# A change to a kernel

A Trainium2 kernel in raw Bass. Each change is traced through the code before it is run; then its result is given, and at the end why.

## The inputs

From the reference program:

~~~python
D_MODEL = 1024
BATCH = 1
SEQ = 1024
DEPTH = 2
HEAD_DIM = 64
N_MIXERS = 2
A_Q_HEADS = 16
A_KV_HEADS = 4
A_HALF_WINDOW = 128
B_GROUPS = ((128, 1), (512, 4), (2048, 16))
B_Q_HEADS = 8
B_KV_HEADS = 2
D_FF = -(-8 * D_MODEL // (3 * 256)) * 256
A_QKV = (A_Q_HEADS + 2 * A_KV_HEADS) * HEAD_DIM
B_QKV = len(B_GROUPS) * (B_Q_HEADS + 2 * B_KV_HEADS) * HEAD_DIM
A_OUT = A_Q_HEADS * HEAD_DIM
B_OUT = B_Q_HEADS * HEAD_DIM
N_A_LAYERS = (DEPTH + 1) // 2
N_B_LAYERS = DEPTH // 2
RMS_EPS = 1e-6
NEG = -1e30
DEPTH_2 = 1
MIX_WIDTH = D_MODEL
SSM_WIDTH = MIX_WIDTH // 2
CONV_WIDTH = MIX_WIDTH - SSM_WIDTH
SSM_GROUP = 16
SSM_N_GROUPS = SSM_WIDTH // SSM_GROUP
SSM_STATE = 64
CONV_HEAD_DIM = 64
CONV_N_HEADS = CONV_WIDTH // CONV_HEAD_DIM
CONV_K = 3
DT_MIN = 0.001
DT_MAX = 0.1
EPS = 1e-6
IN_COLS = 2 * SSM_WIDTH + 4 * CONV_WIDTH
_drawn_inputs = setup_inputs
def setup_inputs(seed=0):
    out = dict(first_inputs(seed))
    for name, value in second_inputs(seed + 1).items():
        if name != "x":
            out[name + "_2"] = value
    return out
def setup_inputs(seed=0):
    import zlib
    import numpy as np
    out = dict(_drawn_inputs(seed))
    spreads = {}
    factors = {'norm_mix': 4.277,
     'a_sink': 62.376,
     'norm_gain_2': 3.372,
     'ssm_a_re_2': 64.0,
     'ssm_a_im_2': 49.672,
     'ssm_log_dt_2': 51.712,
     'ssm_b_re_2': 64.0,
     'ssm_b_im_2': 64.0,
     'ssm_c_re_2': 64.0,
     'ssm_c_im_2': 64.0,
     'ssm_d_2': 3.426,
     'b_glu_2': 200.0,
     'final_norm_gain_2': 23.882}
    for name, (base, spread) in spreads.items():
        noise = np.random.default_rng([zlib.crc32(name.encode()), seed]).standard_normal(out[name].shape)
        drawn = base * np.exp(spread * noise) if base else spread * noise
        out[name] = jnp.asarray(drawn.astype(out[name].dtype))
    for name, factor in factors.items():
        out[name] = (out[name] * factor).astype(out[name].dtype)
    return out
~~~

## The kernel

This version passes the check below. Parts that the changes do not touch are left out, as marked.

~~~python
from contextlib import ExitStack
import concourse.bass as bass
import numpy as np
from concourse import mybir
F32 = mybir.dt.float32
F32R = mybir.dt.float32r
ALU = mybir.AluOpType
ACT = mybir.ActivationFunctionType
P = 128
D = 1024
S = 1024
KC = D // P
ST = S // P
HALF = 512
# ... lines 15 to 28 left out
class Unit:
    def __init__(self, layer, head, group, dil, chunks, first, pad, slope):
        self.layer, self.head, self.group, self.dil = layer, head, group, dil
        self.chunks = chunks
        self.first = first
# ... lines 34 to 109 left out
    use = Ledger()
# ... lines 111 to 197 left out
def two_blocks_kernel(nc, x, x_rows, c, ada_tiles, columns, ffn_w_in, ffn_w_out, a_tiles, a_w_out, a_sink,
# ... lines 199 to 203 left out
    with ctx:
        def sb(name, shape, dt=F32):
            return ctx.enter_context(nc.sbuf_tensor(name, shape, dt))
        def sem(name):
            return ctx.enter_context(nc.semaphore(name))
        with ExitStack() as parts:
            def part(name, shape):
                return parts.enter_context(nc.sbuf_tensor(name, shape, F32R))
# ... lines 212 to 240 left out
        psum = ctx.enter_context(nc.psum_tensor("psum", [P, 4096], F32))
        acc = [psum[:, 1024 * d:1024 * d + 1024] for d in range(4)]
# ... lines 243 to 251 left out
        for layer, (n_out, width, keys, vals) in enumerate(((8, 384, S, 8), (12, 256, S + P, 9))):
            o_, q_, k_, vt_, v_, s_, p_, b_, d_, e_ = places(
                n_out * S, 4 * S, 2 * keys, keys, 2 * vals * DH, 8 * width, 8 * width, 8 * width, width, 0 if layer == 0 else P)
# ... lines 255 to 308 left out
        bank = {"a": psum[:, 3072:3584], "b": psum[:, 3584:4096], "c": psum[:, 2048:2560], "e": psum[:, 2560:3072]}
# ... lines 310 to 395 left out
        scores_ready = sem("scores_ready")
        scores_read = sem("scores_read")
# ... lines 398 to 453 left out
        lag_used = sem("lag_used")
        gained_last = sem("gained_last")
        x_spilled = [sem(f"x_spilled{k}") for k in range(KC)]
        h2_ready = sem("h2_ready")
        var5_ready = sem("var5_ready")
        var_ready = sem("var_ready")
        tile_high = sem("tile_high")
        tile_split = sem("tile_split")
        u_step = sem("u_step")
        y_high_ready = sem("y_high_ready")
        y_split = sem("y_split")
        turned_high = sem("turned_high")
        turned_split = sem("turned_split")
        stored = sem("stored")
        block = ctx.enter_context(nc.Block())
        win_rows = [ffn_w_in[l].rearrange("(k p) n -> p k n", p=P) for l in range(2)]
        wout_rows = [ffn_w_out[l].rearrange("(f p) n -> p f n", p=P) for l in range(2)]
        wo_rows = [a_w_out[0].rearrange("(k p) n -> p k n", p=P), b_w_out[0].rearrange("(k p) n -> p k n", p=P)]
        x_columns = x_rows.rearrange("(k p) t -> p k t", p=P)
        in2_rows = w_in_2[0].rearrange("(k p) n -> p k n", p=P)
        glu_rows = w_glu_2[0].rearrange("(k p) n -> p k n", p=P)
        out2_rows = w_out_2[0].rearrange("(k p) n -> p k n", p=P)
        def acc_number(name):
            return ACC[name][:2]
        def product_number(f, s, name):
            return 7 * s + (147 * f + PRODUCTS.index(name) - 6)
        def operand_number(f, s, turn, name):
            return 7 * s + (151 * f + turn.index(name) - 2)
        def first_number(f, name):
            return 151 * f + FIRST_TURN.index(name) + 1
        def combined_number(f, s, name):
            return 4 * s + (84 * f + COMBINED.index(name) - 3)
        def kept_number(f, s, name):
            return 4 * s + (84 * f + KEPT.index(name) - 3)
        def added_number(f, s, name):
            return 4 * s + (84 * f + ADDED.index(name) - 3)
        def read_by(last):
            if last[0] == "downs":
                return down_done, KC * STEPS * (last[1] + 1)
            if last[0] == "product":
                return product_done, product_number(last[1], STEPS - 1, last[2])
            if last[0] in ("kv", "q0", "q1"):
                return proj_ready[1], bank_use(1, last[0] + "1", last[1]) + 1
            if last[0] == "u step":
                return u_step, last[1] + 1
            d, number = acc_number(last)
            return acc_ready[d], number
        def tile_parts(name):
            s = WTS[name][0]
            return wpair[s][:, 0:1024], w_low[s][:, 1024:2048], w_low[s][:, 0:1024]
        def first_place(what, half):
            at = S * ("kv", "q0", "q1").index(what) + HALF * half
            return psum[:, at:at + HALF]
        def squared(n, k):
            return last_squares[k] if n == 6 else hT[:, k, :]
        def split_at(t, last):
            u, n = t // 8, t % 8
            if u + 1 < last and n in (1, 4):
                return ("q0" if n == 1 else "q1"), u + 1
            if u + 2 < last and n == 7:
                return "kv", u + 2
            if u + 1 == last and n in (1, 2, 3) and n < (3 if u < 4 else 4):
                return "wo", int(u >= 4), n - 1
            return None
        def alone(t):
            return t // 8 in (3, 9)
        def s_place(t):
            lay = LAY[UNITS[t // 8].layer]
            if not alone(t):
                return lay["s"][:, t % 2]
# ... lines 524 to 531 stand in the diff
        def as_f32(ap):
            return ap.bitcast(F32)
        def half_of(ap, half, dil):
            return in_sequence(ap, dil)[:, :, HALF * half // dil:HALF * (half + 1) // dil]
        def by_dilation(ap, dil):
            return ap.rearrange("p (a r) -> p r a", r=dil)
        def in_sequence(ap, dil):
            return ap.rearrange("p (r a) -> p r a", r=dil)
        @block.sync
        def _(sp):
            def into(name):
                s, last, _ = WTS[name]
                if last:
                    done, number = read_by(last)
                    sp.wait_ge(done, number)
                return wpair[s], w_landed[s]
            def load(name, rows, k):
                w, landed = into(name)
                sp.dma_start(w[:, :].rearrange("p (k n) -> p k n", k=k), rows).then_inc(landed, 16)
            def load_tile(name, rows, k):
                w, landed = into(name)
                sp.dma_start(w[:, 0:1024].rearrange("p (k n) -> p k n", k=k), rows).then_inc(landed, 16)
            def load_mix(what, u):
                w, landed = into((what, u))
                tiles, first = (a_tiles, 0) if u < 4 else (b_tiles, 4)
                sp.dma_start(w[:, 0:1024], tiles[3 * (u - first) + ("kv", "q0", "q1").index(what)]).then_inc(landed, 16)
            def load_steps(f, following):
                lasts, _ = WTS[("ffn", f)]
                def part(name, s, ahead=0):
                    row, col = RAW.index(name) % 2, RAW.index(name) // 2
                    sp.dma_start(part_raw[name].rearrange("p (k n) -> p k n", k=4),
                                 win_rows[f][:, 4 * row:4 * row + 4, bass.ds(P * s + (FF * col + P * ahead), P)]).then_inc(part_landed[name], 16)
                def down(h, s):
                    sp.dma_start(down_raw[h].rearrange("p (f n) -> p f n", f=1),
                                 wout_rows[f][:, bass.ds(s, 1), HALF * h:HALF * h + HALF]).then_inc(down_landed[h], 16)
                def step(s, first=False, last=None):
                    if not last:
                        if not first:
                            sp.wait_ge(combined, combined_number(f, s, "S1"))
                            part("A21", s + 1)
                    if not first:
                        sp.wait_ge(down_done, 8 * s + (176 * f - 8))
                        down(1, s - 1)
                    if not last:
                        sp.wait_ge(product_done, product_number(f, s, "P1"))
                        part("A11", s, ahead=1)
                        sp.wait_ge(product_done, product_number(f, s, "P2"))
                        part("A12", s + 1)
                        if first:
                            sp.wait_ge(combined, combined_number(f, s, "S1"))
                            part("A21", s + 1)
                        sp.wait_ge(part_split, operand_number(f, s, OPERANDS, "A22"))
                        part("A22", s + 1)
                    if last:
                        last(0)
                    sp.wait_ge(down_done, 8 * s + (176 * f - 4))
                    down(0, s)
                    if last:
                        last(1)
                done, number = read_by(lasts[1])
                sp.wait_ge(done, number)
                for name in FIRST_TURN:
                    part(name, 0)
                done, number = read_by(lasts[0])
                sp.wait_ge(done, number)
                for h in range(2):
                    down(h, 0)
                for name in ("A21", "A22"):
                    sp.wait_ge(part_split, first_number(f, name))
                    part(name, 1)
# ... lines 602 to 695 left out
        def _(pool):
# ... lines 697 to 723 left out
            def bias_tables(u):
                a = UNITS[u]
                lay = LAY[a.layer]
                w = P * a.chunks
                src = lay["dist16"] if a.dil == 16 else lay["dist"]
                if u % 4 >= 2 or u >= 6:
                    pool.wait_ge(scores_read, 32 * (u - 1))
# ... lines 731 to 869 left out
            for j in range(TB):
                cmul(cpow[:, 0, :, j + 1, :], cpow[:, 1, :, j + 1, :], cpow[:, 0, :, j, :], cpow[:, 1, :, j, :], turns(a_r, GC), turns(a_i, GC), minus=True)
            nc.gpsimd.memset(phase[:, 0, :, 0:1], 1.0)
            after(nc.gpsimd.memset(phase[:, 1, :, 0:1], 0.0))
            for k in range(7):
                n = 2 ** k
                tr, ti = turn_r[:, 16 * k:16 * k + 16], turn_i[:, 16 * k:16 * k + 16]
                for at in range(0, n, 32):
                    m = min(32, n - at)
                    cmul(phase[:, 0, :, n + at:n + at + m], phase[:, 1, :, n + at:n + at + m],
                         phase[:, 0, :, at:at + m], phase[:, 1, :, at:at + m], turns(tr, m), turns(ti, m))
            nc.gpsimd.memset(lag_, 0.0).then_inc(powers_ready, 1)
            pool.wait_ge(powers_ready, 1)
            for half in range(2):
                pool.wait_ge(lag_ready, half + 1)
                for i in range(TB):
                    pool.dma_start(lag[GC * i:GC * i + GC, NP * half:NP * half + NP, GC * i:P],
                                   by_lag[half].rearrange("p g j h -> p g (j h)")[:, :, 0:P - GC * i]).then_inc(lag_landed, 16)
        @block.tensor
        def _(pe):
            def take(name):
                d, number, freed = ACC[name]
                if freed:
                    pe.wait_ge(acc_free[d], freed)
                return acc[d], acc_ready[d]
            def weights(name):
                s, _, landed = WTS[name]
                pe.wait_ge(w_landed[s], landed)
                return wpair[s]
            def dense(dst, chunks, w, src, first=True, last=True):
                for n, k in enumerate(chunks):
                    for t in range(2):
                        mm = nc.tensor.matmul(dst[:, HALF * t:HALF * t + HALF], w(k), src(k)[:, HALF * t:HALF * t + HALF],
                                              start=first and n == 0, stop=last and n == len(chunks) - 1)
                return mm
            def split_products(dst, chunks, high, low, src_high, src_low, wait=None, first=True, last=True, halves=range(2)):
                for n, k in enumerate(chunks):
                    if wait:
                        wait(k)
                    for w, srcs in ((high, (src_high, src_low)), (low, (src_high,))):
                        for m, src in enumerate(srcs):
                            for t in halves:
                                mm = nc.tensor.matmul(dst[:, HALF * t:HALF * t + HALF], w(k), src(k)[:, HALF * t:HALF * t + HALF],
                                                      start=first and n == 0 and w is high and m == 0,
                                                      stop=last and n == len(chunks) - 1 and w is low)
                return mm
            def spare_products(n, dst=psum[:, 3584:3840]):
                for _ in range(n):
                    nc.tensor.matmul(dst, ident[:, :], pick[:, 0:2, :], start=True, stop=True)
            def norm(n):
                dst, ready = take(("norm sum", n))
                spare_products(3 if n in (1, 3) else 8, psum[:, 0:256] if n == 2 else psum[:, 3584:3840])
                for t in range(ST):
                    if n in (1, 3) and t == 0:
                        pe.wait_ge(half_summed, 1 + n // 2)
                    if t == (ST // 2 if n in (1, 3) else 0):
                        pe.wait_ge(squares_summed, (KC - 1) * (norm_turn(n) + 1))
                    mm = nc.tensor.matmul(dst[:, t:t + 1], squared(n, 0)[:, P * t:P * t + P], ones[:, :], start=True, stop=True)
                mm.then_inc(ready, 1)
                if n == 6:
                    return
                dst, ready = take(("norm spread", n))
                spare_products(3)
                pe.wait_ge(rstd_ready, n + 1)
                for t in range(ST):
                    mm = nc.tensor.matmul(dst[:, P * t:P * t + P], rst[:, n, 4, t:t + 1].to_broadcast([P, P]), ident[:, :], start=True, stop=True)
                mm.then_inc(ready, 1)
                spare_products(8)
            def tile_of(name, k):
# ... lines 939 to 946 stand in the diff
                    if k == 0:
                        pe.wait_ge(proj_free[half], bank_use(half, use, u))
                    project_chunk(u, what, half, k, psum[:, HALF * half:HALF * half + HALF])
            def project_chunk(u, what, half, k, dst):
                high, low = tile_of((what, u), KC)
                rows = slice(HALF * half, HALF * half + HALF)
                nc.tensor.matmul(dst, high[:, k, :], hT_high[:, k, rows], start=k == 0, stop=False)
                nc.tensor.matmul(dst, high[:, k, :], h_low_mix[:, k, rows], start=False, stop=False)
                mm = nc.tensor.matmul(dst, low[:, k, :], hT_high[:, k, rows], start=False, stop=k == KC - 1)
                if k == KC - 1:
                    mm.then_inc(proj_ready[half], 1)
            def project_first(u):
                for k in range(KC):
                    if u == 0:
                        for n in range(k + 2 if k else 0, min(k + 3, KC)):
                            turn_x(n)
                    pe.wait_ge(h_ready, KC * 2 * UNITS[u].layer + k + 1)
                    for what in ("kv", "q0"):
                        for half in range(2):
                            project_chunk(u, what, half, k, first_place(what, half))
                for k in range(KC):
                    if k == 6:
                        turn_values(u)
                    for half in range(2):
                        project_chunk(u, "q1", half, k, first_place("q1", half))
            def turn_x(k):
                dst, ready = take(("xn", k))
                pe.wait_ge(scaled_ready, ST)
                for t in range(ST):
                    mm = nc.tensor.matmul(dst[:, P * t:P * t + P], x_start[:, t, P * k:P * k + P], scaled_ident[:, t, :], start=True, stop=True)
                mm.then_inc(ready, 1)
            def turn_values(u):
                lay = LAY[UNITS[u].layer]
                pe.wait_ge(proj_free[0], bank_use(0, "v", u))
                pe.wait_ge(proj_free[1], bank_use(1, "kv1", u) + (2 if u in (0, 4) else 1))
                if u == 4:
                    pe.wait_ge(pad_ready, 2)
                for n in range(UNITS[u].vtiles):
                    at = DH * n if n < ST else 3072
                    mm = nc.tensor.transpose(psum[:, at:at + DH], lay["vT"][0:DH, P * n:P * n + P], ident[0:DH, 0:DH])
                mm.then_inc(proj_ready[0], 1)
            def scores(t, pair):
                u, n = t // 8, t % 8
                a, lay = UNITS[u], LAY[UNITS[u].layer]
                if n == 0:
                    for half in range(2):
                        pe.wait_ge(proj_free[half], bank_use(half, f"q{pair}{half}", u) + 1)
                    pe.wait_ge(k_ready, 4 * (u + 1))
                lo, hi = a.window(n)
                key = P * n + a.first + a.pad
                for h in (2 * pair, 2 * pair + 1):
                    e = 4 * t + h
# ... lines 999 to 1005 stand in the diff
                                     lay["k"][rows, u % 2, key + lo:key + hi], start=True, stop=True).then_inc(scores_ready, 1)
            def turn(t):
                u, n = t // 8, t % 8
                lay = LAY[UNITS[u].layer]
                pe.wait_ge(p_ready, t + 1)
                if t:
                    pe.wait_ge(pt_read, t)
                for m, (c, _) in enumerate(UNITS[u].parts(n)):
                    for h in range(4):
                        mm = nc.tensor.transpose(psum[:, 2048 + HALF * m + P * h:2048 + HALF * m + P * h + P],
                                                 s_place(t)[:, h, P * c:P * c + P], ident[:, :])
                mm.then_inc(pt_ready, 1)
            def outputs(t):
                u, n = t // 8, t % 8
                lay = LAY[UNITS[u].layer]
                parts = UNITS[u].parts(n)
                if n == 0:
                    pe.wait_ge(proj_free[0], bank_use(0, "v", u) + 1)
                pe.wait_ge(pt_read, t + 1)
                if t:
                    pe.wait_ge(o_read, t)
                for m, (_, vt) in enumerate(parts):
                    pt = lay["pt"][:, t % 2, HALF * m:HALF * m + HALF].rearrange("p (m r q) -> p r m q", m=2, r=2)
                    for r in range(2):
                        mm = nc.tensor.matmul(psum[DH * r:DH * r + DH, 3584:3840], lay["v"][:, u % 2, vt, :], pt[:, r],
                                              start=m == 0, stop=m == len(parts) - 1)
                mm.then_inc(o_ready, 1)
            def attention(first, last):
                if first:
                    _, freed = ACC[("mix", UNITS[first].layer)]
                    for d in range(2):
# ... lines 1037 to 1048 stand in the diff
                    if t + 1 < 8 * last:
                        scores(t + 1, 0)
                        scores(t + 1, 1)
                    if 8 * last - 8 <= t <= 8 * last:
                        turn(t - 1)
                    if first == 0 and t == 33:
                        first_output(range(2))
                    if t >= 8 * last - 8:
                        outputs(t - 2)
            def first_output(chunks):
                dst, ready = take(("wo", 0, 0)) if 0 in chunks else (acc[0], acc_ready[0])
                high, low = tile_of(("wo", 0, 0), KC)
                mm = split_products(dst, chunks, lambda k: high[:, k, :], lambda k: low[:, k, :], lambda k: o_high[0][k], lambda k: o_low[0][k],
                                    lambda k: pe.wait_ge(o_split, k + 1), 0 in chunks, KC - 1 in chunks)
                if KC - 1 in chunks:
                    mm.then_inc(ready, 1)
            def feed(l, f):
                _, freed = ACC[("ffn", l)]
                def by_chunk(ap):
                    return ap.rearrange("p (k n) -> p k n", k=4)
                def first_step():
                    for d in range(4):
                        if freed[d]:
                            pe.wait_ge(acc_free[d], freed[d])
                    for k in range(KC):
                        pe.wait_ge(h_ready, KC * (2 * l + 1) + k + 1)
                        names = ("A11", "A21") if k < 4 else ("A12", "A22")
                        pe.wait_ge(part_split, first_number(f, names[1]))
                        for dst, name in zip(acc, names):
                            high, low = by_chunk(part_high[name]), by_chunk(part_low[name])
                            mm = split_products(dst, [k], lambda k: high[:, k % 4, :], lambda k: low[:, k % 4, :], lambda k: hT_high[:, k, :],
                                                lambda k: h_low[:, k, :], None, k == 0, k == KC - 1)
                        if k % 4 == 3:
                            mm.then_inc(first_done, 1)
                def product(s, name, operand, dst, high_of, low_of, start=True):
                    pe.wait_ge(part_split, operand_number(f, s, OPERANDS, operand))
                    high, low = by_chunk(part_high[operand]), by_chunk(part_low[operand])
                    for k in range(4):
                        nc.tensor.matmul(bank[dst], high[:, k, :], high_of(k), start=start and k == 0, stop=False, skip_group_check=not start)
                        nc.tensor.matmul(bank[dst], high[:, k, :], low_of(k), start=False, stop=False, skip_group_check=not start)
                        mm = nc.tensor.matmul(bank[dst], low[:, k, :], high_of(k), start=False, stop=k == 3, skip_group_check=not start)
                    mm.then_inc(product_done, 1)
                def with_h(s, name, operand, dst, first, half):
                    rows = slice(HALF * half, HALF * half + HALF)
                    product(s, name, operand, dst, lambda k: hT_high[:, first + k, rows], lambda k: h_low[:, first + k, rows])
                def with_token(s, name, operand, dst, token, start=True):
                    product(s, name, operand, dst, lambda k: token_high[token][:, k, :], lambda k: token_low[token][:, k, :], start)
                def down(s, b, ms, first=False, places=(0, 1) * 4):
                    for m in ms:
                        h, before = m // 4, [n for n in range(m) if places[n] == places[m]]
                        if m == 0:
                            pe.wait_ge(hid_high_made, s + (STEPS * f + 1))
                        if m % 4 == 0:
                            pe.wait_ge(down_split, 2 * s + (2 * STEPS * f + 1 + h))
                        if before:
                            pe.wait_ge(down_added, 8 * s + (176 * f + before[-1] + 1))
                        elif not first and places[m] < 2:
                            pe.wait_ge(down_added, 8 * s + (176 * f + places[m] - 1))
                        cols = slice(P * (m % 4), P * (m % 4) + P)
                        dst, high, low = acc[places[m]], down_high[h][:, cols], down_low[h][:, cols]
                        for n, (w, src) in enumerate(((high, hid_high_at[b]), (low, hid_high_at[b]), (high, hid_low_at[b]))):
                            if m == 0 and n == 2:
                                pe.wait_ge(hid_parts, s + (STEPS * f + 1))
                            for t in range(2):
                                mm = nc.tensor.matmul(dst[:, HALF * t:HALF * t + HALF], w, src[:, t, :], start=n == 0, stop=n == 2)
                        mm.then_inc(down_done, 1)
                def step(s, b, first=False, last=False):
                    if not first:
                        pe.wait_ge(product_added, added_number(f, s - 1, "X1"))
                    with_h(s, "P1", "A11", "a", 0, 0)
# ... lines 1119 to 1156 left out
            def project_o(layer, m, chunks, tile, at):
                dst, ready = take(("wo", layer, m))
                high, low = tile_of(tile, chunks)
                wait = (lambda k: pe.wait_ge(o_split, KC * layer + k + 1)) if m == 0 else None
                for halves in ((range(2),) if m < KC - 1 else ((0,), (1,))):
                    split_products(dst, range(chunks), lambda k: high[:, k, at:at + P], lambda k: low[:, k, at:at + P],
                                   lambda k: o_high[layer][k], lambda k: o_low[layer][k], wait, halves=halves).then_inc(ready, 1)
# ... lines 1164 to 1171 left out
            for g, dil in enumerate((1, 4, 16)):
                dst, ready = take(("lse", g))
                for n in range(ST):
                    rows = arena[:, 12288 + 64 * g + 8 * n:12288 + 64 * g + 8 * n + 32]
                    for q in range(4):
                        if dil == 1:
                            if q != n // 2:
                                continue
                            cols, at = ident[:, :], P * (n % 2)
                        elif dil == 4:
                            if q // 2 != n % 2:
                                continue
# ... lines 1184 to 1190 left out
            def alpha(m, g):
                turn, place = 3 * m + g, alpha_place(m, g)
                if m == 0:
                    pe.wait_ge(share_split, g + 1)
                if turn > 1:
                    pe.wait_ge(alpha_read, turn - 1)
                for n, q in enumerate((0, 2, 1, 3)):
                    if n > 1:
                        pe.wait_ge(pick_step, 4 * turn + n - 1)
# ... lines 1200 to 1278 left out
            def z_with_lags(e):
                dst, ready = take(("z", e))
                high, low = tile_of(("z", e), KC)
                for k in range(KC):
                    mm = split_products(dst, [k], lambda k: high[:, k, :], lambda k: low[:, k, :], lambda k: hT_high[:, k, :],
                                        lambda k: h_low_mix[:, k, :], None, k == 0, k == KC - 1)
                    for n in (8 * e + k,) if e == 0 else (8 + 2 * k, 9 + 2 * k) if k < 4 else ():
                        if n % 4 == 0:
                            take(("lag", n // 4))
                        for r in range(2):
                            pair = lag_pair(n // 4, n % 4, r)
                        if n % 4 == 3:
                            pair.then_inc(acc_ready[2 + n // 4 % 2], 1)
# ... lines 1292 to 1434 left out
        def _(act):
# ... lines 1436 to 1578 left out
            def queries(u, m, half):
                a = UNITS[u]
                act.wait_ge(proj_ready[half], bank_use(half, f"q{m}{half}", u) + 1)
                src = psum[:, HALF * half:HALF * half + HALF] if u not in (0, 4) else first_place(f"q{m}", half)
                nc.scalar.activation(half_of(LAY[a.layer]["q"][:, u % 2, m, :], half, a.dil), by_dilation(src, a.dil), ACT.Copy,
                                     scale=1 / 8).then_inc(proj_free[half], 1)
            def exponentials(t):
                u, n = t // 8, t % 8
                a, lay = UNITS[u], LAY[UNITS[u].layer]
                ti = t if a.layer == 0 else t - 32
                lo, hi = a.window(n)
                if a.layer == 0:
# ... lines 1591 to 1597 left out
            def turned_copy(t):
# ... lines 1599 to 1603 left out
                nc.scalar.activation(LAY[UNITS[u].layer]["pt"][:, t % 2, 0:cols], psum[:, 2048:2048 + cols], ACT.Copy).then_inc(pt_read, 1)
# ... lines 1605 to 1631 left out
            def o_highs(layer, k):
                nc.scalar.activation(o_high[layer][k], LAY[layer]["oT"][:, k, :], ACT.Copy).then_inc(o_high_ready, 1)
# ... lines 1634 to 1783 left out
        def _(dve):
# ... lines 1785 to 1898 left out
            def feed(l, f):
# ... lines 1900 to 1904 left out
                def combine(s, name, first=False):
# ... lines 1906 to 1914 left out
                    elif name == "S1":
# ... lines 1916 to 2017 left out
                combine(1, "S3", first=True)
                low(1, "A11")
                token(0, "T3", "T2", "T3", slice(0, 4))
                token(1, "T2", "T2", "T1", slice(0, 2))
                for t in range(2):
                    dve.wait_ge(gate_ready, 2 * STEPS * f + t + 1)
                    dve.wait_ge(first_done, 2 * f + 2)
                    nc.vector.tensor_tensor(hid_raw[0][:, t, :], gate_half[:, t, :], acc[1][:, HALF * t:HALF * t + HALF], ALU.mult).then_inc(hid_made, 1)
                combine(1, "S2", first=True)
                combine(1, "S4", first=True)
                low(1, "A12")
                down_lows(0, 0)
                hidden_low(0, 0)
                token_lows(1, "T3")
                low(1, "S3")
                token(2, "T2", "T2", "T1", slice(2, 4))
                second_step()
                with dve.Fori(0, (STEPS - 4) // 2) as i:
                    for b in range(2):
                        step(2 * i + (2 + b), b)
                step(STEPS - 2, 0)
                if l == 1:
                    first, second = (vec[:, GAINS + 8 * n:GAINS + 8 * n + 8] for n in (4, 5))
                    nc.vector.tensor_tensor(gain[:, 4, :], first, first, ALU.mult)
                    nc.vector.tensor_tensor(gain[:, 5, :], first, second, ALU.mult).then_inc(gg_ready, 1)
                    dve.wait_ge(gg_ready, KC + 1)
                step(STEPS - 1, 2, last=True)
                tile_lows(("conv", 0, 0) if l else ("kv", 4))
                for m in range(KC):
                    add_down(STEPS - 1, m, acc[LAST_PLACES[m]])
                    if m == 0:
                        down_lows(STEPS - 1, 1)
                    if l == 0:
                        sum_squares(2, m - 1)
                    if l == 1 and m == 1:
                        tile_lows(("conv", 0, 1))
                    if l == 1 and m >= 5:
                        gained_low(m - 5)
            def keys_values(u, half):
                a, lay = UNITS[u], LAY[UNITS[u].layer]
                dve.wait_ge(proj_ready[half], bank_use(half, f"kv{half}", u) + 1)
                src = psum[:, HALF * half:HALF * half + HALF]
                for row in (0, DH):
                    dst = lay["k"][row:row + DH, u % 2, a.pad:a.pad + S]
                    nc.vector.tensor_copy(half_of(dst, half, a.dil), by_dilation(src[0:DH], a.dil)).then_inc(k_ready, 1)
                dst = lay["vT"][0:DH, a.pad:a.pad + S]
                nc.vector.tensor_copy(half_of(dst, half, a.dil), by_dilation(src[DH:P], a.dil)).then_inc(proj_free[half], 1)
            def values(u):
                a = UNITS[u]
                v = LAY[a.layer]["v"][:, u % 2]
                dve.wait_ge(proj_ready[0], bank_use(0, "v", u) + 1)
                if a.vtiles > ST:
                    nc.vector.tensor_copy(v[:, ST, :], psum[:, 3072:3072 + DH])
                nc.vector.tensor_copy(v[:, 0:ST, :].rearrange("p n d -> p (n d)"), psum[:, 0:HALF]).then_inc(proj_free[0], 1)
            def biased(t, pair):
                u, n = t // 8, t % 8
                a, lay = UNITS[u], LAY[UNITS[u].layer]
                ti = t if a.layer == 0 else t - 32
                lo, hi = a.window(n)
                if pair == 0:
                    if n == 0:
                        dve.wait_ge(bias_ready, 4 * (u + 1))
                    if t >= 2:
                        dve.wait_ge(pt_ready, t - 2 if alone(t) else t - 1)
                    if a.layer == 1 and a.chunks == 2:
                        if lo > 0:
                            nc.vector.memset(lay["s"][:, t % 2, :, 0:lo], 0.0)
                        if hi < P * a.chunks:
                            nc.vector.memset(lay["s"][:, t % 2, :, hi:P * a.chunks], 0.0)
# ... lines 2087 to 2093 stand in the diff
                if pair == 0:
                    return
                dve.wait_ge(scores_read, 4 * t + 4)
                nc.vector.tensor_scalar(stat_n[:, ti, :], stat_m[:, ti, :], -1.0, None, ALU.mult).then_inc(max_ready, 1)
                if a.layer == 0:
                    dve.wait_ge(max_ready, t + 1)
                    nc.vector.tensor_tensor(stat_s[:, t, 0, :], sink[:, 4 * a.head:4 * a.head + 4], stat_n[:, t, :], ALU.add).then_inc(sink_ready, 1)
            def normalised(t):
                u, n = t // 8, t % 8
                a, lay = UNITS[u], LAY[UNITS[u].layer]
                ti = t if a.layer == 0 else t - 32
                lo, hi = a.window(n)
                dve.wait_ge(exp_ready, t + 1)
                total = stat_l[:, ti, :]
                if a.layer == 0:
                    total = stat_s[:, t, 2, :]
                    after(nc.vector.tensor_tensor(total, stat_l[:, t, :], stat_s[:, t, 1, :], ALU.add))
                after(nc.vector.reciprocal(stat_i[:, ti, :], total))
                for h in range(4):
                    s = s_place(t)[:, h, lo:hi]
                    ins = nc.vector.tensor_scalar(s, s, stat_i[:, ti, h:h + 1], None, ALU.mult)
                ins.then_inc(p_ready, 1)
            def outputs(t):
                u, n = t // 8, t % 8
                a, lay = UNITS[u], LAY[UNITS[u].layer]
                m = 4 * a.group + 2 * a.head if a.layer == 1 else 2 * a.head
                dve.wait_ge(o_ready, t + 1)
                dst, rows = lay["oT"][:, m:m + 2, :], psum[:, 3584:3840].rearrange("p (m q) -> p m q", m=2)
                if a.dil == 1:
                    dst = dst[:, :, P * n:P * n + P]
                elif a.dil == 4:
                    dst = dst.rearrange("p m (a r) -> p m r a", r=4)[:, :, n // 2, P * (n % 2):P * (n % 2) + P]
                else:
                    dst = dst.rearrange("p m (a r) -> p m r a", r=16)[:, :, 2 * n:2 * n + 2, :]
                    rows = rows.rearrange("p m (r a) -> p m r a", r=2)
                nc.vector.tensor_copy(dst, rows).then_inc(o_read, 1)
            def attention(first, last):
                tile_lows(("q1", first))
                keys_values(first, 0)
                keys_values(first, 1)
                values(first)
                tile_lows(("kv", first + 1))
                for t in range(8 * first, 8 * last + 3):
                    u, n = t // 8, t % 8
                    if n == 5 and u + 1 < last:
                        values(u + 1)
                    if t < 8 * last:
                        biased(t, 0)
                    if 8 * first < t < 8 * last - 8:
                        normalised(t - 1)
                    if t < 8 * last:
                        biased(t, 1)
                    if 8 * last - 8 <= t <= 8 * last:
                        normalised(t - 1)
                    if 8 * first <= t - 2 < 8 * last - 10:
                        outputs(t - 2)
                    if t > 8 * last - 8:
                        outputs(t - 3)
                    for k in ({32: (0, 1), 33: (2,)}.get(t, ()) if first == 0 else ()):
                        o_lows(0, k)
                    if n in (1, 3) and u + 1 < last:
                        keys_values(u + 1, n // 2)
                    name = split_at(t, last)
                    if name:
                        tile_lows(name)
                    if t < 23 and n != 1:
                        piece(7 * u + (0, 2, 3, 4, 5, 6, 7).index(n))
                    if t == 36:
                        dve.wait_ge(cond_ready, 2)
                    if 36 <= t < 68:
                        late_piece(t - 36)
            def o_lows(layer, k):
                dve.wait_ge(o_high_ready, KC * layer + k + 1)
                nc.vector.tensor_tensor(o_low[layer][k], LAY[layer]["oT"][:, k, :], as_f32(o_high[layer][k]), ALU.subtract).then_inc(o_split, 1)
# ... lines 2168 to 2495 left out
    for i, (shape, dtype) in enumerate(_OUTS):
# ... lines 2497 to 2501 left out
~~~

## The check

Each version is built for the chip and then run in the instruction-level simulator with its race detector on. The run must end, and the outputs must be finite and agree with the reference within bounds. A version can fail by a data race, a semaphore race, a deadlock, NaN or inf, wrong values, a read of memory that it has not written, or a refusal by the build. The simulator fills memory that was never written with NaN and refuses most reads of bytes that still belong to an earlier tile.

## Change 1, to the kernel above

~~~diff
--- before.py
+++ after.py
@@ -524,8 +524,13 @@
             n = t % 8 % 3
             return lay["s"][:, n - 1] if n else lay["third"]
         def score_place(t, h):
-            at = (0 if alone(t) and h >= 2 else S) + HALF * (h % 2)
-            return psum[:, at:at + HALF]
+            if t < 32 or alone(t):
+                at = (0 if alone(t) and h >= 2 else S) + HALF * (h % 2)
+                return psum[:, at:at + HALF]
+            at = S + HALF * (h % 2) + 256 * (h // 2)
+            return psum[:, at:at + 256]
+        def together(t):
+            return t >= 32 and t % 8 and not alone(t)
         def alpha_place(m, g):
             at = 2048 + S * ((3 * m + g) % 2)
             return psum[:, at:at + S]
@@ -939,8 +944,8 @@
                 pe.wait_ge(tile_split, SPLITS.index(name) + 1)
                 _, high, low = tile_parts(name)
                 return (v.rearrange("p (k n) -> p k n", k=k) for v in (high, low))
-            def project(u, slot):
-                for i in range(3 * slot, 3 * slot + 3):
+            def project(u, pieces):
+                for i in pieces:
                     if i == 28:
                         turn_values(u)
                     what, half, use, k = piece_of(u, i)
@@ -999,7 +1004,9 @@
                     if alone(t) and (h >= 2 or n):
                         if n:
                             pe.wait_ge(scores_read, e - 3)
-                    elif e >= 2:
+                    elif a.layer == 1 and pair == 0:
+                        pe.wait_ge(scores_read, 4 * t)
+                    elif e >= 2 and not together(t):
                         pe.wait_ge(scores_read, e - 1)
                     rows = slice(DH * (h % 2), DH * (h % 2) + DH)
                     nc.tensor.matmul(score_place(t, h)[:, lo:hi], lay["q"][rows, u % 2, h // 2, P * n:P * n + P],
@@ -1037,12 +1044,21 @@
                         pe.wait_ge(acc_free[d], freed[d])
                 project_first(first)
                 for t in range(8 * first, 8 * last - 8):
+                    u, n = t // 8, t % 8
                     scores(t, 0)
-                    project(t // 8 + 1, 2 * (t % 8))
+                    if together(t):
+                        scores(t, 1)
+                        if t - 2 >= 8 * first:
+                            outputs(t - 2)
+                        project(u + 1, range(6 * n, 6 * n + 4))
+                        turn(t - 1)
+                        project(u + 1, range(6 * n + 4, 6 * n + 6))
+                        continue
+                    project(u + 1, range(6 * n, 6 * n + 3))
                     scores(t, 1)
                     if t - 2 >= 8 * first:
                         outputs(t - 2)
-                    project(t // 8 + 1, 2 * (t % 8) + 1)
+                    project(u + 1, range(6 * n + 3, 6 * n + 6))
                     if t > 8 * first:
                         turn(t - 1)
                 for t in range(8 * last - 9, 8 * last + 2):
@@ -2087,7 +2103,7 @@
                 for h in (2 * pair, 2 * pair + 1):
                     e = 4 * t + h
                     start = sink[:, 4 * a.head + h:4 * a.head + h + 1] if a.layer == 0 else LOWEST
-                    dve.wait_ge(scores_ready, e + 1)
+                    dve.wait_ge(scores_ready, 4 * t + 3 + h % 2 if together(t) else e + 1)
                     nc.vector.tensor_tensor_reduce(out=s_place(t)[:, h, lo:hi], in0=score_place(t, h)[:, lo:hi], in1=lay["bias"][:, u % 2, h, lo:hi],
                                                    scale=1.0, scalar=start, op0=ALU.add, op1=ALU.max,
                                                    accum_out=stat_m[:, ti, h:h + 1]).then_inc(scores_read, 1)
~~~

### Trace

1. Hunks in order.
 - `score_place`: for t >= 32 outside the `alone` units, 256-column places at `S + HALF * (h % 2) + 256 * (h // 2)`. New `together(t)`.
 - `project(u, pieces)`: takes a range instead of a slot; pieces wait on `proj_free`.
 - PE `scores`: a new `scores_read` wait of 4t for layer 1 pair 0; no wait for pair 1 when `together`.
 - PE `attention`: when `together`, both pairs first, then `outputs(t - 2)`, four pieces, `turn(t - 1)`, two pieces.
 - DVE `biased`: the `scores_ready` wait becomes `4 * t + 3 + h % 2` when `together`.

2. Which tiles change? `alone` holds for units 3 and 9, so t = 24..31 and 72..79. Layer 1 starts at t = 32 (`ti = t if a.layer == 0 else t - 32`). The new places serve t = 32..71. `together` holds for n = 1..7 of units 4..8; at n = 0 it gives 0, which is false.

3. Places: S = 1024. h=0 has columns 1024..1279, h=2 has 1280..1535 (bank 2). h=1 has 1536..1791, h=3 has 1792..2047 (bank 3). Does a window fit in 256? Layer 1 is laid out with width 256, and `biased` fills up to `P * a.chunks`, with chunks of 2 as its wide case. `[:, lo:hi]` stays within 256. Bytes of different heads are disjoint.

4. Does the second `start=True` in a bank harm head 0? The Trainium skill's PSUM page says `first_mm` clears the bank's written-bits, not its data. Each score is one matmul with `start=True, stop=True`, so no open sum is lost.

5. Row tiles: `rows = slice(DH * (h % 2), ...)` gives K = 64 at partition 0 or 64. The PSUM page warns that two TensorE writes from different row tiles into one bank collide. Heads 0 and 2 share rows 0..63 and bank 2; heads 1 and 3 share rows 64..127 and bank 3. Neighbouring matmuls of different row tiles go to different banks. This closes on `HALF * (h % 2)`.

6. PE write against DVE read, `together`, t = 33. PE waits `scores_read` >= 132, all reads through t = 32, then issues heads 0..3, bringing `scores_ready` to 133..136. DVE waits 4*33+3 = 135 for h=0: heads 0, 1 and 2 are complete, so bank 2 is quiet, while head 3 may be writing bank 3. For h=1 it waits 136, when bank 3 is quiet. For h=2 and h=3 it waits 135 and 136, already met. Matmuls complete in program order by the skill's TensorE page, so the count names those heads. PE returns to bank 2 only at t = 34, after `scores_read` >= 136. No conflict.

7. n = 0, t = 40. Pair 0 waits 160. DVE reads h=0 at 161 while PE may write head 1 in bank 3. Pair 1 is not `together`, so it waits e - 1: h=2 (e = 162) waits 161, head 0 read; h=3 waits 162, head 1 read. Head 2's write can overlap only head 1's read, in bank 3. DVE reads h=2 at 163, when PE may be writing bank 3. Closed.

8. The joins. At t = 32 pair 0 waits 128, all 32 tiles of layer 0, a reachable count. Banks 2 and 3 also held `first_place("q0", ...)`; the n == 0 wait on `proj_free[half]` for `q0` still stands. Banks 4 and 5 held `q1`; the pair 1 wait covers those, before any turn. At t = 72, h < 2 fails `alone(t) and (h >= 2 or n)` and takes the new branch: wait 288, every t = 71 read. h >= 2 uses banks 0 and 1 under the n == 0 `proj_free` waits, as written. At t = 73 the wait e - 3 = 289 means head 0 of t = 72 has been read. Layer 0 keeps `e - 1`, since `together` is false there.

9. Can the stronger wait lock? `scores(t, 0)` needs DVE through `biased(t - 1, 1)`, which comes after `normalised(t - 2)`. That needs `exp_ready`, from scores PE issued earlier. `biased(t, 0)` waits `pt_ready` t - 1, the turn of t - 2, issued in PE trip t - 1. `turn(t - 1)` waits `p_ready` t, from `normalised(t - 1)`, which DVE runs after `biased(t, 0)`; that waits for `scores_ready` 4t + 4, already issued. At the end, `scores(72, 0)` is in the second loop's t = 71 trip, after `turn(70)`; `biased(71, 1)` needs only scores already issued and `normalised(70)`. No cycle.

10. Pieces: n = 1 gives 6..9 and 10..11; n = 4 gives 24..27 and 28..29; n = 7 gives 42..45 and 46..47. n = 0 gives 0..2 and 3..5. All 48 in order, none repeated. `turn_values` at i == 28 now follows `turn(t - 1)` in trip n = 4; DVE's `values(u + 1)` is at n = 5, before `biased`. Its other wait, `kv1` freed, comes from `keys_values(u + 1, 1)` at n = 3. With 8 chunks per group, `kv0` ends at 7 (n = 1) and `kv1` at 15 (n = 2), each in time for the DVE trips n = 1 and n = 3, and each before that trip's `turn`. If the groups go on as q00, q01, q10, q11, the `q0` tile starts at 16 (n = 2), after the split at the end of n = 1, and `q1` at 32 (n = 5), after n = 4.

11. Question: can ACT's `queries` now close a cycle? Under that order, q00's last piece, 23, comes after `turn(t - 1)` in n = 3, and q01's piece 31 comes after `outputs(t - 2)` in n = 5. A cycle needs ACT to stand in `queries` ahead of `exponentials(t - 1)` or `turned_copy(t - 2)` in those trips. ACT's order and `piece_of` are left out, so this stays a residual risk. On the printed lines, q00 is needed only by i = 28, one trip later, so nothing requires such an early place.

12. Is an implied order lost? PE still issues `outputs(t - 2)` before `turn(t - 1)` in every trip, so slot reuse of `pt` and bank 7 keeps its order, with `pt_read` and `o_read` unchanged. `turn` for two chunks writes banks 4 and 5, `outputs` bank 7 and pieces banks 0 and 1: none is the score banks. The `continue` skips only the old tail, whose turn condition `t > 8 * first` is always true for n >= 1.

13. Other users: `bias_tables` waits `scores_read` 32 * (u - 1), whose counts per tile are unchanged. Each of `scores_ready` and `scores_read` is raised by one engine in order, so no wait can be met by another increment. No new buffer or operand type appears.

14. Weighing: the riskiest new access is the DVE read of head 0 in the bank that head 2 writes. The wait `4 * t + 3 + h % 2`, together with PE's `scores_read` wait of 4t, closes it; the parity choice closes the row-tile hazard. The only open point is the unseen ACT order of step 11, a possible deadlock without printed support. The forecast is a pass.

Verdict before the run: it passes the check (chance of passing: 83 in 100).

### Result

The version passed the check. It also gave the right result on a Trainium2 chip.

## Why change 1 passed

A near version failed with a data race:

~~~text
PsumBankConflict: PSUM bank conflict (core 0): PE WRITE(psum) and the earlier DVE READ(psum) both use PSUM bank 2, partitions 0-31, and nothing orders them: the earlier instruction is DVE instruction #1458 and engine PE is only synchronized with DVE instructions through #1456.
[cut]
~~~

From that version to this one:

~~~diff
--- before.py
+++ after.py
@@ -530,4 +530,6 @@
             at = S + HALF * (h % 2) + 256 * (h // 2)
             return psum[:, at:at + 256]
+        def together(t):
+            return t >= 32 and t % 8 and not alone(t)
         def alpha_place(m, g):
             at = 2048 + S * ((3 * m + g) % 2)
@@ -1000,8 +1002,10 @@
                 for h in (2 * pair, 2 * pair + 1):
                     e = 4 * t + h
-                    if a.layer == 1 or (alone(t) and (h >= 2 or n)):
-                        if n or not alone(t) or h < 2:
+                    if alone(t) and (h >= 2 or n):
+                        if n:
                             pe.wait_ge(scores_read, e - 3)
-                    elif e >= 2:
+                    elif a.layer == 1 and pair == 0:
+                        pe.wait_ge(scores_read, 4 * t)
+                    elif e >= 2 and not together(t):
                         pe.wait_ge(scores_read, e - 1)
                     rows = slice(DH * (h % 2), DH * (h % 2) + DH)
@@ -1043,5 +1047,5 @@
                     u, n = t // 8, t % 8
                     scores(t, 0)
-                    if first and n:
+                    if together(t):
                         scores(t, 1)
                         if t - 2 >= 8 * first:
@@ -2100,5 +2104,5 @@
                     e = 4 * t + h
                     start = sink[:, 4 * a.head + h:4 * a.head + h + 1] if a.layer == 0 else LOWEST
-                    dve.wait_ge(scores_ready, e + 1)
+                    dve.wait_ge(scores_ready, 4 * t + 3 + h % 2 if together(t) else e + 1)
                     nc.vector.tensor_tensor_reduce(out=s_place(t)[:, h, lo:hi], in0=score_place(t, h)[:, lo:hi], in1=lay["bias"][:, u % 2, h, lo:hi],
                                                    scale=1.0, scalar=start, op0=ALU.add, op1=ALU.max,
~~~

The easiest break is a PE score write into a bank that DVE is still reading. For t from 32 to 71, heads 0 and 2 share bank 2 and heads 1 and 3 share bank 3, so disjoint columns do not help. The message shows that the checker refuses unordered accesses to one bank, and the Trainium skill's PSUM page likewise keys collisions by bank and quadrant.

The near version let layer 1 scores wait only `pe.wait_ge(scores_read, e - 3)`, which covers reads through score e - 4. For t from 33 to 71, the preceding score in the same bank is e - 2. For head 2, that is head 0 of the same tile; for head 0, it is head 2 of the tile before. The message does not name the pair; it is likely one of these. DVE also started at `e + 1`, so it could read head 0 before head 2 was written.

This version closes both directions. `pe.wait_ge(scores_read, 4 * t)` makes PE wait for every read of earlier tiles. In `together` tiles, `4 * t + 3 + h % 2` holds the reads of heads 0 and 1 until heads 2 and 3 are written. At n = 0, the `e - 1` wait makes head 2 follow head 0's read and head 3 follow head 1's. At t = 33 the numbers are 132 for PE and 135 and 136 for DVE.

The trace in hindsight. The forecast was right, and for the real cause: steps 6 and 7 decide it, and their counts recount correctly.

Step 12 has false words: "PE still issues `outputs(t - 2)` before `turn(t - 1)` in every trip". That holds only in the first loop's trips that contain both. The second loop prints `turn(t - 1)` before `outputs(t - 2)`, unchanged by this edit. Step 8's "Layer 0 keeps `e - 1`" is also too wide: at t = 25 to 31 the `alone` branch keeps `e - 3`, and heads 2 and 3 of t = 24 have no `scores_read` wait; both are as before.

Step 10's group boundaries, and step 11, rest on `piece_of`, `bank_use` and ACT's order, all left out. Step 3 rests on an unprinted `window`. The pass settles step 11's doubt for the run made: no deadlock occurred. The reported chip result was also right.

To carry over. When score places that used separate turns of a PSUM bank are packed two to a bank, check the semaphore counts by bank in both directions: the writer against the other half's read, and the reader against the other half's write.
